# A change to a kernel

A Trainium2 kernel in Tile. Each change is traced through the code before it is run; then its result is given, and at the end why.

## The inputs

From the reference program:

~~~python
D_MODEL = 1024
BATCH = 1
SEQ = 2048
DEPTH = 1
DEC_BATCH = 8
DEC_SEQ = 8
PAST_LEN = 16384
PAGE_SIZE = 128
N_META = 16
D_CONV = D_MODEL
CONV_W = 31
D_POOL = D_MODEL
POOL_WINDOWS = (2, 4, 8, 16)
N_POOL_GROUPS = len(POOL_WINDOWS)
POOL_GC = D_POOL // N_POOL_GROUPS
POOL_MAX = max(POOL_WINDOWS)
D_FF = ((8 * D_MODEL // 3 + 127) // 128) * 128
FFN_CONV_W = 3
D_IN = 2 * D_CONV + D_POOL + 2 * D_MODEL
EPS = 1e-6
kernel_name = "hybrid_conformer_pool_convffn_decoder_step"
_first_inputs = setup_inputs
_narrow_inputs = setup_inputs
~~~

The reference program's inputs, by name, type and shape:

~~~text
x_prompt: float32 [1, 2048, 1024]
x_sample: float32 [8, 8, 1024]
state_conv: float32 [1, 8, 30, 1024]
state_pool: float32 [1, 8, 15, 1024]
state_ffn: float32 [1, 8, 2, 5632]
meta_tokens: float32 [16, 1024]
norm1_g: float32 [1, 1024]
w_in: float32 [1, 1024, 5120]
conv_dw: float32 [1, 31, 1024]
conv_b: float32 [1, 1024]
ln_g: float32 [1, 1024]
ln_b: float32 [1, 1024]
w_conv_out: float32 [1, 1024, 1024]
w_pool: float32 [1, 4, 256, 256]
pool_scale: float32 [1, 1024]
w_out: float32 [1, 1024, 1024]
norm2_g: float32 [1, 1024]
w_up: float32 [1, 1024, 5632]
ffn_dw: float32 [1, 3, 5632]
w_down: float32 [1, 2816, 1024]
final_g: float32 [1024]
~~~

## The kernel

This version passes the check below. Parts that the changes do not touch are left out, as marked.

~~~python
import sys
from contextlib import ExitStack
import concourse.bass as bass
import concourse.tile as tile
from concourse import mybir
from concourse._compat import with_exitstack
F32 = mybir.dt.float32
F32R = mybir.dt.float32r
I32 = mybir.dt.int32
AF = mybir.ActivationFunctionType
ALU = mybir.AluOpType
P = 128
D = 1024
KC = D // P
F = 2816
FC = F // P
CW = 31
HC = CW - 1
WINS = (2, 4, 8, 16)
HP = 15
NS = 8
TS = 8
NSAMP = NS * TS
N_META = 16
SEQ = 2048
# ... lines 26 to 37 stand in the diff
O_N1, O_N2, O_FG, O_CB, O_LG, O_LB, O_PS, O_DW = 0, 8, 16, 24, 32, 40, 48, 56
O_FD = O_DW + KC * CW
# ... lines 40 to 63 stand in the diff
        self.log = {}
        self.ring = {}
    @staticmethod
    def span(ap):
        return ap.offset, ap.offset + 1 + sum((n - 1) * s for s, n in ap.ap[1:])
    def over(self, ap):
        lo, hi = self.span(ap)
        return [v for (a, b), v in self.log.get(ap.tensor.name, {}).items() if a < hi and lo < b]
    def ready(self, ap, eng=None):
        return max((v[0][0] + (LATE if v[0][1] != eng else 0.0) for v in self.over(ap)), default=0.0)
    def put(self, eng, cost, outs, ins, late=0.0):
# ... lines 75 to 84 left out
    def alloc(self, tag, bufs, ap):
        ring = self.ring.setdefault(tag, [])
        if len(ring) >= bufs:
            old = self.log.get(ring[-bufs], {})
            end = max((max(v) for v in old.values()), default=(0.0, ""))
            self.log.setdefault(ap.tensor.name, {})[self.span(ap)] = [end, (0.0, "")]
        ring.append(ap.tensor.name)
        return ap
class Unit:
# ... lines 94 to 99 stand in the diff
@with_exitstack
def trunk(ctx: ExitStack, tc: tile.TileContext, A, O):
    nc = tc.nc
    cpool = ctx.enter_context(tc.tile_pool(name="cpool", bufs=1))
# ... lines 104 to 110 stand in the diff
        uid[0] += 1
        return f"{s}_{uid[0]}"
    def S(cols, dt=F32, what="s"):
        assert cols <= S_COLS
        t = spool.tile([P, cols], dt, tag="s", name=nm(what))
        held.append(t)
        return t
    held = []
    def room(k):
        def ok():
            held[:] = [t for t in held if sys.getrefcount(t) > 3]
            return len(held) + k <= S_SLOTS - RESERVE
# ... lines 123 to 129 stand in the diff
            n *= d
        return n
    def tt(out, a, b, op):
        nc.vector.tensor_tensor(out=out, in0=a, in1=b, op=op)
        pace.put("dve", size(out) / 0.96 + 68 + 60 * (b.space == bass.MemoryType.PSUM), [out], [a, b])
    def stt(out, a, s, b, op0, op1):
        nc.vector.scalar_tensor_tensor(out=out, in0=a, scalar=s, in1=b, op0=op0, op1=op1)
        fixed = (68 if isinstance(s, float) else 129) + SMALL * (size(out) < 128)
        pace.put("dve", size(out) / 0.96 + fixed, [out], [a, b])
    def ts(out, a, s1, s2, op0, op1=None):
        if op1 is None:
            nc.vector.tensor_scalar(out=out, in0=a, scalar1=s1, scalar2=None, op0=op0)
        else:
            nc.vector.tensor_scalar(out=out, in0=a, scalar1=s1, scalar2=s2, op0=op0, op1=op1)
        pace.put("dve", size(out) / 1.92 + 130, [out], [a])
    def act(out, a, func, **kw):
        nc.scalar.activation(out, a, func, **kw)
        ptr = sum(not isinstance(v, float) for v in kw.values())
        pace.put("act", size(out) / 1.2 + 93 + 93 * ptr + 51 * (a.space == bass.MemoryType.PSUM), [out], [a])
    def pcopy(out, a):
        nc.gpsimd.tensor_copy(out, a)
        pace.put("pool", 220.0, [out], [a])
    def load(out, src):
        nc.sync.dma_start(out=out, in_=src)
        pace.put("dma", size(out) * P * 4 / 340.0, [out], [], late=2000.0)
    def store(dst, src):
        nc.sync.dma_start(out=dst, in_=src)
        pace.put("dma", size(src) * P * 4 / 340.0, [], [src], late=2000.0)
    def mm(out, lhsT, rhs, start, stop, rate=1.0):
        nc.tensor.matmul(out, lhsT=lhsT, rhs=rhs, start=start, stop=stop)
        pace.put("pe", size(out) * rate / 2.4 + 2.5, [out], [lhsT, rhs])
    cst = cpool.tile([P, NCST], F32, tag="cst", name="cst")
    half = cpool.tile([P, O_FD - O_LG], F32, tag="half", name="half")
    ones = cpool.tile([P, P], F32, tag="ones", name="ones")
    ahist = cpool.tile([P, KC, HC], F32, tag="ahist", name="ahist")
    phist = cpool.tile([P, KC, HP], F32, tag="phist", name="phist")
    hhist = [cpool.tile([P, KC, 2], F32R, tag=f"hhist{i}", name=f"hhist{i}") for i in range(2)]
    uhist = cpool.tile([P, 2 * FC, 2], F32, tag="uhist", name="uhist")
    def col(o):
# ... lines 169 to 208 stand in the diff
            wsplits[j] = Task(("w", j), w_split(j))
            wstate["split"] += 1
    def w_ahead(i, first):
        w_start(first)
        split_upto(min(i + SURE, first + LEAD - 1))
    def split_upto(i):
        for j in sorted(wsplits):
            if j <= i:
# ... lines 217 to 259 stand in the diff
        ts(q, m, 0.375, 1.25, ALU.mult, ALU.add)
        tt(q, q, m, ALU.mult)
        stt(r, q, 1.875, r, ALU.add, ALU.mult)
# ... lines 263 to 281 stand in the diff
            q = None
            if c < KC:
                s = yield from src(c)
                yield from room(1)
                q = S(n)
                act(q, s, AF.Square)
                del s
            if prev is not None:
                yield at(prev)
                if acc is None:
                    acc = prev
# ... lines 293 to 296 left out
    def x_load(b, c, c0=0, c1=None):
        c1 = WIDTHS[b] if c1 is None else c1
        x = S(c1 - c0)
        load(x, A["x"][c, :, COL0[b] + c0 : COL0[b] + c1])
        return x
    def staggered(first):
        prev = None
        for c in range(KC + 1):
            cur = None
            if c < KC:
                cur = first(c)
                if not isinstance(cur, tuple):
                    cur = yield from cur
            if prev:
                x, hi, lo = prev
                yield at(hi)
                tt(lo, x, hi.bitcast(F32), ALU.subtract)
# ... lines 314 to 333 stand in the diff
        yield from room(3)
        xs = [x_load(b, c) for c in range(2)]
        def src(c):
            x = xs.pop(0)
            if c + 2 < KC:
# ... lines 339 to 342 left out
    def h_make(b, last):
        while ("rstd1", b) not in R:
            yield "cond", lambda: ("rstd1", b) in R
        W, r = WIDTHS[b], R["rstd1", b]
        xs = []
        h = []
        R["h", b] = h
        def first(c):
            while len(xs) + c < min(c + AHEAD, KC):
                yield from room(1)
                xs.append(x_load(b, len(xs) + c))
            x = xs.pop(0)
            yield at(x)
            stt(x, x, col(O_N1 + c), r, ALU.mult, ALU.mult)
            yield from room(2)
            hi, lo = S(W, F32R), S(W, F32R)
            act(hi, x, AF.Copy)
            h.append((hi, lo))
            return x, hi, lo
        yield from staggered(first)
        if last:
            del R["rstd1", b]
    def past(b, key, c, rows, src, bufs):
        if NPB[b] == WIDTHS[b]:
            return None
        def pre():
            t = mpool.tile([P, NS, rows + TS], F32, tag=key, name=nm(key), bufs=bufs)
# ... lines 370 to 412 stand in the diff
            acc = odd if k % 2 else o
            stt(acc, s[:, :, k : k + TS], col(O_DW + c * CW + k), acc, ALU.mult, ALU.add)
            if k % 2:
                yield
        tt(o, o, odd, ALU.add)
        R["sc", c] = o
    def conv_pair(b, c):
# ... lines 420 to 431 stand in the diff
            k = CW - 1
            act(cv[:, :n], a[:, k : k + n], AF.Identity, scale=hcol(O_DW + cc * CW + k), bias=col(O_CB + cc))
            if n != WIDTHS[b]:
                act(cv[:, n:].rearrange("p (a c) -> p a c", a=NS), R.pop(("sc", cc)), AF.Copy)
            yield at(cv)
# ... lines 437 to 440 left out
    def conv_norm(b):
        W = WIDTHS[b]
# ... lines 443 to 447 left out
        acc = None
        for c in range(KC):
            cv = yield from sums(c)
            if c == 1:
                yield from room(1)
                acc = S(W)
                tt(acc, R["cv", b, 0], cv, ALU.add)
            elif c:
                tt(acc, acc, cv, ALU.add)
        yield at(acc)
        ps = rsums(acc, W)
        del acc
# ... lines 460 to 466 stand in the diff
            cv = R["cv", b, c]
            tt(cv, cv, mu, ALU.subtract)
            yield
# ... lines 470 to 476 stand in the diff
    def silu(b):
        W = WIDTHS[b]
        R["s", b] = []
        stage = {}
        for c in range(KC + 2):
            if c < KC:
                ok = lambda: R.get(("cvn", b), 0) > c
# ... lines 484 to 486 left out
                cv = R.pop(("cv", b, c))
# ... lines 488 to 492 left out
            if 0 < c <= KC:
                cv, t = stage.pop(c - 1)
                yield at(cv)
                stt(t, t, 1.0, cv, ALU.add, ALU.mult)
                hi, lo = S(W, F32R), S(W, F32R)
# ... lines 498 to 500 left out
            if c > 1:
                t, hi, lo = stage.pop(c - 2)
                yield at(hi)
                tt(lo, t, hi.bitcast(F32), ALU.subtract)
                R["s", b].append((hi, lo))
# ... lines 506 to 524 stand in the diff
            cur, step, L = u, 1, u.shape[-1]
            while step < WINS[g]:
                if len(u.shape) == 2:
                    nxt = S(L)
                else:
                    nxt = mpool.tile(list(u.shape), F32, tag="pu2", name=nm("uw"), bufs=2)
                lo = 2 * step - 1
                tt(nxt[..., lo:L], cur[..., lo:L], cur[..., lo - step : L - step], ALU.add)
                cur, step = nxt, 2 * step
# ... lines 534 to 542 left out
        if b == 0:
            e = mpool.tile([P, 16], F32, tag="e", name=nm("e"), bufs=2)
            tt(e, cur[:, HP : HP + 16], cst[:, O_IC + 16 * g : O_IC + 16 * g + 16], ALU.mult)
            tt(pf[:, :16], e, u[:, HP : HP + 16], ALU.subtract)
        hi, lo = S(W, F32R), S(W, F32R)
        act(hi, pf, AF.Copy)
        yield at(hi)
        tt(lo, pf, hi.bitcast(F32), ALU.subtract)
# ... lines 551 to 574 stand in the diff
        yield at(hi)
        tt(lo, q, hi.bitcast(F32), ALU.subtract)
        R.setdefault(("m", b), []).append((hi, lo))
    def x_again(b):
# ... lines 579 to 677 stand in the diff
        o = S(KC * HC).rearrange("p (a c) -> p a c", a=KC)
        act(o, ahist, AF.Copy, scale=0.5)
        store(O["conv_p"], o)
        store(O["pool_p"], phist)
        del o
        ok = lambda: R.get("uhist") == 2 * FC
        while not ok():
            yield "cond", ok
        store(O["ffn_p"], uhist)
    units = []
# ... lines 688 to 695 stand in the diff
            u.joined = True
    def add_task(name, gen, start=0, after=()):
# ... lines 698 to 711 stand in the diff
            ps = box.pop()
# ... lines 713 to 768 stand in the diff
            box = []
            def mmf(w):
# ... lines 771 to 788 stand in the diff
            if k == 2:
                mark["mid", b] = len(units)
# ... lines 791 to 901 stand in the diff
            add_task(("cv", b + 1), conv_norm(b + 1), after=[("sc", c) for c in range(KC)] if b + 1 == SBLK else ())
    add_task(("hist",), histories(), mark["WO", NBLK - 1])
    now = {"i": 0}
    def step(t, force=False):
        if not force and t.cond is not None and t.cond[0] != "at" and not t.cond[1]():
            return False
        t.cond = None
        try:
            y = next(t.gen)
        except StopIteration:
            t.done = True
            return True
        t.cond = y
        if force and y is not None and y[0] == "cond" and not y[1]():
            raise RuntimeError(f"{t.name} can't be forced")
        return True
    posts = []
    def wait(t):
        return t.cond[1] if t.cond is not None and t.cond[0] == "at" else 0.0
    def under_way():
# ... lines 922 to 928 stand in the diff
    def force(name):
        t = tasks[name]
        for other in t.after:
            force(other)
        free = pace.free
        while not t.done:
            if wait(t) <= free["dve"]:
# ... lines 936 to 938 left out
            if any(wait(o) <= free["dve"] and step(o) for o in live):
                continue
            o = min([t] + [o for o in live if free["dve"] < wait(o)], key=wait)
            free["dve"] = wait(o)
# ... lines 943 to 948 left out
    def drip():
        free = pace.free
        while free["dve"] < free["pe"] - SLACK:
# ... lines 952 to 955 left out
            if any(wait(t) <= free["dve"] and step(t) for t in live):
                continue
            soon = [t for t in live if free["dve"] < wait(t) < free["pe"] - SLACK]
            if not soon:
                break
            t = min(soon, key=wait)
            free["dve"] = wait(t)
            step(t)
# ... lines 964 to 977 stand in the diff
        i = 0
        while i < len(units):
            now["i"] = i
            e = i + 1
            while e < len(units) and units[e].joined:
                e += 1
            group = units[i:e]
            needs = [name for u in group for name in u.needs]
            flush(0 if group[0].wait or any(not tasks[name].done for name in needs) else 1)
            if i == 0:
                force(needs[0])
                act(half, cst[:, O_LG:O_FD], AF.Copy, scale=0.5)
# ... lines 990 to 996 stand in the diff
                    drip()
            for u in group:
                posts.append(Task("post", u.post()))
            if e < len(units):
# ... lines 1001 to 1007 left out
_OUTS = {
# ... lines 1009 to 1016 left out
def kernel(**inputs):
# ... lines 1018 to 1020 left out
    I = {k: np.asarray(v) for k, v in inputs.items()}
    def cols(v):
        return v.reshape(-1, P).T
# ... lines 1024 to 1032 left out
    samp = I["x_sample"].reshape(NSAMP, D)
# ... lines 1034 to 1038 left out
    cst = np.concatenate(
        [
            cols(I["norm1_g"][0]), cols(I["norm2_g"][0]), cols(I["final_g"]), cols(I["conv_b"][0]),
            cols(I["ln_g"][0]), cols(I["ln_b"][0]), cols(I["pool_scale"][0]),
            I["conv_dw"][0].reshape(CW, KC, P).transpose(2, 1, 0).reshape(P, KC * CW),
            I["ffn_dw"][0].reshape(3, 2 * FC, P).transpose(2, 1, 0).reshape(P, 2 * FC * 3),
# ... lines 1045 to 1052 left out
        "w_in": wtiles(I["w_in"][0]),
        "w_co": wtiles(I["w_conv_out"][0]),
        "w_out": wtiles(I["w_out"][0]),
        "w_up": wtiles(I["w_up"][0]),
        "w_dn": wtiles(I["w_down"][0]),
# ... lines 1058 to 1064 left out
    A = {k: nc.dram_tensor(f"in_{k}", v.shape, mybir.dt.from_np(v.dtype), kind="ExternalInput").ap() for k, v in arrays.items()}
    O = {k: nc.dram_tensor(f"out_{k}", s, F32, kind="ExternalOutput").ap() for k, s in _OUTS.items()}
# ... lines 1067 to 1084 left out
~~~

## The check

Each version is built for the chip and then run in the instruction-level simulator with its race detector on. The run must end, and the outputs must be finite and agree with the reference within bounds. A version can fail by a data race, a semaphore race, a deadlock, NaN or inf, wrong values, a read of memory that it has not written, or a refusal by the build. The simulator fills memory that was never written with NaN and refuses most reads of bytes that still belong to an earlier tile. Tile gives a tile its slot at its first write; tiles of one tag take their slots in the order in which the code first writes them, while other ready work may be reordered; a deadlock over slots is found when the kernel is built.

## Change 1, to the kernel above

~~~diff
--- before.py
+++ after.py
@@ -26,12 +26,11 @@
 NP_ALL = N_META + SEQ
 EPS = 1e-6
 MAGIC = float(0x5F3759DF)
-NBLK = 3
-SBLK = 2
+NBLK = 5
+SBLK = NBLK - 1
 TOT = NP_ALL + NSAMP
-_W = TOT // NBLK // 4 * 4
-WIDTHS = [_W + 4 * (i >= NBLK - (TOT - NBLK * _W) // 4) for i in range(NBLK)]
-assert sum(WIDTHS) == TOT and all(w % 4 == 0 for w in WIDTHS)
+WIDTHS = [424, 426, 426, 426, 426]
+assert sum(WIDTHS) == TOT and all(w % 2 == 0 for w in WIDTHS)
 COL0 = [sum(WIDTHS[:i]) for i in range(NBLK)]
 NPB = [w - (NSAMP if i == SBLK else 0) for i, w in enumerate(WIDTHS)]
 WMAX = max(WIDTHS)
@@ -40,24 +39,21 @@
 O_IC = O_FD + 2 * FC * 3
 O_ID = O_IC + 4 * 16
 NCST = O_ID + P
-S_SLOTS = 52
+S_SLOTS = 76
 S_COLS = max(HC + WMAX, WMAX + 2)
-W_BUFS = 4
-RAW_BUFS = 2
+W_BUFS = 5
+RAW_BUFS = 3
+PS_BUFS = 8
 F_GROUPS = (6, 5, 5, 6)
-LEAD = 4
+LEAD = W_BUFS
 SURE = 2
 LATE = 130.0
 AHEAD = 4
-RESERVE = 3
+RESERVE = 4
 SLACK = 200.0
 SMALL = 16
 JOIN = 3
-LAST_GROUPS = (8, 7, 7)
-OWN = 4
 POOL_ORDER = (1, 0, 3, 2)
-BOTH, FIRST, SECOND = (0, 1), (0,), (1,)
-SPLIT = (FIRST, SECOND)
 class Pace:
     def __init__(self):
         self.free = dict(pe=0.0, dve=0.0, act=0.0, pool=0.0, dma=0.0)
@@ -94,6 +90,11 @@
     def __init__(self, w, mm, post, needs, wait):
         self.w, self.mm, self.post, self.needs, self.wait = w, mm, post, needs, wait
         self.joined = False
+class Weight:
+    def __init__(self, key, src):
+        self.key, self.src, self.n = key, src, src.shape[1]
+        self.raw = self.hi = self.lo = None
+        self.known = self.again = False
 class Task:
     def __init__(self, name, gen):
         self.name, self.gen, self.done, self.cond, self.start, self.after = name, gen, False, None, 0, ()
@@ -104,7 +105,8 @@
     spool = ctx.enter_context(tc.tile_pool(name="spool", bufs=S_SLOTS))
     wpool = ctx.enter_context(tc.tile_pool(name="wpool", bufs=W_BUFS))
     mpool = ctx.enter_context(tc.tile_pool(name="mpool", bufs=2))
-    ppool = ctx.enter_context(tc.tile_pool(name="ppool", bufs=4, space=bass.MemoryType.PSUM))
+    ppool = ctx.enter_context(tc.tile_pool(name="ppool", bufs=PS_BUFS, space=bass.MemoryType.PSUM))
+    dpool = ctx.enter_context(tc.tile_pool(name="dpool", bufs=1, space=bass.MemoryType.DRAM))
     pace = Pace()
     uid = [0]
     def nm(s):
@@ -123,7 +125,7 @@
         if not ok():
             yield "room", ok
     def PSUM():
-        return pace.alloc("ps", 4, ppool.tile([P, 2, 512], F32, tag="ps", name=nm("ps")))
+        return pace.alloc("ps", PS_BUFS, ppool.tile([P, 512], F32, tag="ps", name=nm("ps")))
     def size(ap):
         n = 1
         for d in ap.shape[1:]:
@@ -169,40 +171,47 @@
         return cst[:, o : o + 1]
     def hcol(o):
         return half[:, o - O_LG : o - O_LG + 1]
-    def hw(b):
-        return WIDTHS[b] // 2
-    def cols(b, ts_):
-        return ts_[0] * hw(b), (ts_[-1] + 1) * hw(b)
-    def sb(ap, b, ts_):
-        c0, c1 = cols(b, ts_)
-        return ap[:, c0:c1].rearrange("p (a c) -> p a c", a=len(ts_))
-    def ps_of(ps, b, ts_, off=0):
-        return ps[:, : len(ts_), off : off + hw(b)]
     R = {}
     wq = []
+    kept = {}
     wsplits = {}
-    wstate = {"load": 0, "split": 0, "done": 0}
+    wstate = {"load": 0, "split": 0, "done": 0, "first": 0}
     def w_loads():
-        while wstate["load"] < min(len(wq), wstate["done"] + RAW_BUFS):
-            src, n = wq[wstate["load"]][:2]
-            raw = pace.alloc("raw", RAW_BUFS, wpool.tile([P, n], F32, tag="raw", name=nm("raw"), bufs=RAW_BUFS))
-            load(raw, src)
-            wq[wstate["load"]].append(raw)
+        while True:
+            i = wstate["load"]
+            if i >= min(len(wq), wstate["done"] + RAW_BUFS, wstate["first"] + LEAD):
+                break
+            q = wq[i]
+            n = q.n
+            q.raw = pace.alloc("raw", RAW_BUFS, wpool.tile([P, n], F32, tag="raw", name=nm("raw"), bufs=RAW_BUFS))
+            load(q.raw, q.src)
+            q.lo = pace.alloc("wl", W_BUFS, wpool.tile([P, n], F32R, tag="wl", name=nm("wl")))
+            q.known = q.key in kept
+            if q.known:
+                load(q.lo.bitcast(F32), kept[q.key])
             wstate["load"] += 1
     def w_split(i):
-        while len(wq[i]) < 3:
-            yield "cond", lambda: len(wq[i]) > 2
-        n, raw = wq[i][1], wq[i][2]
-        wh = pace.alloc("wh", W_BUFS, wpool.tile([P, n], F32R, tag="wh", name=nm("wh")))
-        wl = pace.alloc("wl", W_BUFS, wpool.tile([P, n], F32R, tag="wl", name=nm("wl")))
-        wq[i].append((wh, wl))
-        yield "at", max(pace.ready(wh), pace.ready(raw))
-        act(wh, raw, AF.Copy)
-        yield at(wh)
-        tt(wl, raw, wh.bitcast(F32), ALU.subtract)
+        q = wq[i]
+        while q.raw is None:
+            yield "cond", lambda: q.raw is not None
+        q.hi = pace.alloc("wh", W_BUFS, wpool.tile([P, q.n], F32R, tag="wh", name=nm("wh")))
+        yield "at", max(pace.ready(q.hi), pace.ready(q.raw))
+        act(q.hi, q.raw, AF.Copy)
+        if not q.known:
+            yield at(q.hi)
+            tt(q.lo, q.raw, q.hi.bitcast(F32), ALU.subtract)
+            if q.again:
+                stores.append(q)
+        q.raw = None
         wstate["done"] += 1
         w_loads()
+        if len(stores) > 1 or (stores and q.known):
+            p = stores.pop(0)
+            kept[p.key] = dpool.tile([P, p.n], F32, tag=f"keep_{len(kept)}", name=f"keep_{len(kept)}")
+            store(kept[p.key], p.lo.bitcast(F32))
+    stores = []
     def w_start(first):
+        wstate["first"] = first
         w_loads()
         while wstate["split"] < min(len(wq), first + LEAD):
             j = wstate["split"]
@@ -217,43 +226,35 @@
                 t = wsplits.pop(j)
                 while not t.done:
                     step(t, True)
-    def gemm(ps, w, pairs, rng, woff=0):
+    def gemm(ps, w, pairs, c0, c1, woff=0):
         wh, wl = w
         last = len(pairs) - 1
         for k, (xh, xl) in enumerate(pairs):
             w0 = woff + k * P
-            for i, (c0, c1) in enumerate(rng):
-                o = ps[:, i, : c1 - c0]
-                mm(o, wl[:, w0 : w0 + P], xh[:, c0:c1], k == 0, False)
-                mm(o, wh[:, w0 : w0 + P], xl[:, c0:c1], False, False)
-                mm(o, wh[:, w0 : w0 + P], xh[:, c0:c1], False, k == last)
+            o = ps[:, : c1 - c0]
+            mm(o, wl[:, w0 : w0 + P], xh[:, c0:c1], k == 0, False)
+            mm(o, wh[:, w0 : w0 + P], xl[:, c0:c1], False, False)
+            mm(o, wh[:, w0 : w0 + P], xh[:, c0:c1], False, k == last)
             yield
-    def rng(b, ts_, halo=0):
-        h = hw(b)
-        return [(t * h, (t + 1) * h + halo) for t in ts_]
     def at(ap):
         return "at", pace.ready(ap)
     def rsums(acc, n):
-        ps = PSUM()
-        k = 1 if n <= 512 else 2
-        for t in range(k):
-            mm(ps[:, t, : n // k], ones, acc[:, t * (n // k) : (t + 1) * (n // k)], True, True, 4.0)
-        return ps[:, :k, : n // k]
+        ps = PSUM()[:, :n]
+        mm(ps, ones, acc[:, :n], True, True, 4.0)
+        return ps
     def rstd_ps(src, n):
         acc = yield from sumsq(src, n)
         yield at(acc)
-        halves = 1 if n <= 512 else 2
-        h = n // halves
-        cuts = [(t, c) for t in range(halves) for c in [*range(0, h - P + 1, P)] + [h - P] * (h % P > 0)]
+        cuts = [*range(0, n - P + 1, P)] + [n - P] * (n % P > 0)
         k = len(cuts)
         ps = PSUM()
-        for j, (t, c) in enumerate(cuts):
-            mm(ps[:, 0, j : j + 1], acc[:, t * h + c : t * h + c + P], ones[:, :1], True, True, 64.0)
+        for j, c in enumerate(cuts):
+            mm(ps[:, j : j + 1], acc[:, c : c + P], ones[:, :1], True, True, 64.0)
         del acc
         yield at(ps)
         w = mpool.tile([P, 4, 6], F32, tag="rs", name=nm("rs"), bufs=3)
         v, r, m, q = (w[:, i, :k] for i in range(4))
-        ts(v, ps[:, 0, :k], EPS, None, ALU.add)
+        ts(v, ps[:, :k], EPS, None, ALU.add)
         ts(r.bitcast(I32), v.bitcast(I32), -0.5, MAGIC, ALU.mult, ALU.add)
         tt(m, r, r, ALU.mult)
         stt(m, m, -1.0, v, ALU.mult, ALU.mult)
@@ -263,19 +264,17 @@
         tt(m, r, r, ALU.mult)
         stt(m, m, -0.5, v, ALU.mult, ALU.mult)
         stt(r, m, 1.5, r, ALU.add, ALU.mult)
-        for j, (t, c) in enumerate(cuts):
-            mm(ps[:, t, c : c + P], w[:, 1, j : j + 1].to_broadcast([P, P]), cst[:, O_ID : O_ID + P], True, True, 4.0)
+        for j, c in enumerate(cuts):
+            mm(ps[:, c : c + P], w[:, 1, j : j + 1].to_broadcast([P, P]), cst[:, O_ID : O_ID + P], True, True, 4.0)
         yield at(ps)
-        return ps[:, :halves, :h]
+        return ps[:, :n]
     def rstd_of(src, n):
         ps = yield from rstd_ps(src, n)
         yield from room(1)
         out = S(n)
-        act(wide(out, ps), ps, AF.Copy)
+        act(out, ps, AF.Copy)
         yield at(out)
         return out
-    def wide(x, ps):
-        return x.rearrange("p (a c) -> p a c", a=ps.shape[1])
     def sumsq(src, n):
         acc, prev = None, None
         for c in range(KC + 1):
@@ -314,20 +313,21 @@
                 del x, hi, lo
             prev = cur
             yield
-    def norm1_first(ts_):
-        c0, c1 = cols(0, ts_)
-        xs = [x_load(0, c, c0, c1) for c in range(KC)]
+    def norm1_first():
+        xs = [x_load(0, c) for c in range(KC)]
         yield at(xs[0])
         def src(c):
             yield
             return xs[c]
-        r = yield from rstd_of(src, c1 - c0)
-        if ts_[0] == 0:
-            R["h", 0] = [(S(WIDTHS[0], F32R), S(WIDTHS[0], F32R)) for _ in range(KC)]
+        r = yield from rstd_of(src, WIDTHS[0])
+        h = R["h", 0] = []
         def first(c):
-            stt(xs[c], xs[c], col(O_N1 + c), r, ALU.mult, ALU.mult)
-            act(R["h", 0][c][0][:, c0:c1], xs[c], AF.Copy)
-            return xs[c], *(x[:, c0:c1] for x in R["h", 0][c])
+            x = xs[c]
+            stt(x, x, col(O_N1 + c), r, ALU.mult, ALU.mult)
+            hi, lo = S(WIDTHS[0], F32R), S(WIDTHS[0], F32R)
+            act(hi, x, AF.Copy)
+            h.append((hi, lo))
+            return x, hi, lo
         yield from staggered(first)
     def norm1_rstd(b):
         W = WIDTHS[b]
@@ -370,43 +370,34 @@
             load(t, A[src][c])
             R[key, c] = t
         return pre
-    def gate_post(b, c, ts_, ps):
-        if ts_[0] == 0:
-            R["t", b, c] = S(WIDTHS[b])
-        act(sb(R["t", b, c], b, ts_), ps_of(ps, b, ts_), AF.Tanh, scale=0.5)
+    def gate_post(b, c, ps):
+        W = WIDTHS[b]
+        R["t", b, c] = S(W)
+        act(R["t", b, c], ps[:, :W], AF.Tanh, scale=0.5)
         yield
-    def value_post(b, c, ts_, ps):
-        n, h, t = NPB[b], hw(b), R["t", b, c]
-        if ts_[0] == 0:
-            a = S(HC + n)
-            pcopy(a[:, :HC], ahist[:, c, :])
-            R["a", b, c] = [a, None, 0]
-        a = R["a", b, c][0]
-        if n == WIDTHS[b]:
-            stt(sb(a[:, HC:], b, ts_), sb(t, b, ts_), 1.0, ps_of(ps, b, ts_), ALU.add, ALU.mult)
-        else:
+    def value_post(b, c, ps):
+        W, n, t = WIDTHS[b], NPB[b], R.pop(("t", b, c))
+        a = S(HC + n)
+        pcopy(a[:, :HC], ahist[:, c, :])
+        stt(a[:, HC:], t[:, :n], 1.0, ps[:, :n], ALU.add, ALU.mult)
+        if n != W:
             s = R["sa", c]
-            stt(a[:, HC : HC + h], t[:, :h], 1.0, ps[:, 0, :h], ALU.add, ALU.mult)
-            stt(a[:, HC + h : HC + n], t[:, h:n], 1.0, ps[:, 1, : n - h], ALU.add, ALU.mult)
             new = t[:, n:].rearrange("p (a c) -> p a c", a=NS)
-            stt(new, new, 1.0, ps[:, 1, n - h : h].rearrange("p (a c) -> p a c", a=NS), ALU.add, ALU.mult)
+            stt(new, new, 1.0, ps[:, n:W].rearrange("p (a c) -> p a c", a=NS), ALU.add, ALU.mult)
             ts(s[:, :, HC:], new, 0.5, None, ALU.mult)
             store(O["conv_s"][c], s)
-            R["a", b, c][1] = 1
-        if ts_[-1] == 1:
-            pcopy(ahist[:, c, :], a[:, n : n + HC])
-            R["a", b, c][2] = 1
-            del R["t", b, c]
+        pcopy(ahist[:, c, :], a[:, n : n + HC])
+        R["a", b, c] = a
         yield
     def sample_conv(c):
-        ok = lambda: R.get(("a", SBLK, c), (0, 0, 0))[1]
+        ok = lambda: ("a", SBLK, c) in R
         while not ok():
             yield "cond", ok
         s = R.pop(("sa", c))
         o = mpool.tile([P, NS, TS], F32, tag="sc", name=nm("sc"), bufs=KC)
         k = CW - 1
         act(o, s[:, :, k : k + TS], AF.Identity, scale=col(O_DW + c * CW + k), bias=col(O_CB + c))
-        odd = mpool.tile([P, NS, TS], F32, tag="sc2", name=nm("sc2"), bufs=1)
+        odd = mpool.tile([P, NS, TS], F32, tag="sc2", name=nm("sc2"), bufs=KC)
         ts(odd, s[:, :, 1 : 1 + TS], col(O_DW + c * CW + 1), None, ALU.mult)
         yield at(o)
         for k in [0, *range(2, CW - 1)]:
@@ -420,12 +411,12 @@
         n = NPB[b]
         both = []
         for cc in (c, c + 1):
-            ok = lambda cc=cc: R.get(("a", b, cc), (0, 0, 0))[2] and (n == WIDTHS[b] or ("sc", cc) in R)
+            ok = lambda cc=cc: ("a", b, cc) in R and (n == WIDTHS[b] or ("sc", cc) in R)
             while not ok():
                 yield "cond", ok
         yield from room(2)
         for cc in (c, c + 1):
-            a = R.pop(("a", b, cc))[0]
+            a = R.pop(("a", b, cc))
             cv = S(WIDTHS[b])
             R["cv", b, cc] = cv
             both.append((cc, a, cv))
@@ -460,7 +451,7 @@
         yield at(ps)
         yield from room(1)
         mu = S(W)
-        act(mu.rearrange("p (a c) -> p a c", a=2), ps, AF.Copy)
+        act(mu, ps, AF.Copy)
         def src(c):
             if c == 0:
                 yield at(mu)
@@ -470,7 +461,7 @@
             return cv
         ps = yield from rstd_ps(src, W)
         for c in range(KC):
-            cv = wide(R["cv", b, c], ps)
+            cv = R["cv", b, c]
             tt(cv, cv, ps, ALU.mult)
             R["cvn", b] = c + 1
             yield
@@ -506,19 +497,16 @@
                 del t, hi, lo
             yield
     def pool_post(b, c, ps):
-        W, h, n = WIDTHS[b], hw(b), NPB[b]
+        W, n = WIDTHS[b], NPB[b]
         samp = n != W
         g = c // 2
         u = S(HP + n)
         pcopy(u[:, :HP], phist[:, c, :])
+        act(u[:, HP:], ps[:, :n], AF.Copy)
         if samp:
             us = R.pop(("su", c))
-            act(u[:, HP : HP + h], ps[:, 0, :h], AF.Copy)
-            act(u[:, HP + h : HP + n], ps[:, 1, : n - h], AF.Copy)
-            act(us[:, :, HP:], ps[:, 1, n - h : h].rearrange("p (a c) -> p a c", a=NS), AF.Copy)
+            act(us[:, :, HP:], ps[:, n:W].rearrange("p (a c) -> p a c", a=NS), AF.Copy)
             store(O["pool_s"][c], us)
-        else:
-            act(sb(u[:, HP:], b, BOTH), ps_of(ps, b, BOTH), AF.Copy)
         pcopy(phist[:, c, :], u[:, n : n + HP])
         yield at(u)
         def window(u):
@@ -551,24 +539,24 @@
         R["p", b, c] = (hi, lo)
     def wp_post(b, c, ps):
         q = S(WIDTHS[b])
-        act(sb(q, b, BOTH), ps_of(ps, b, BOTH), AF.Copy, scale=hcol(O_PS + c))
+        act(q, ps[:, : WIDTHS[b]], AF.Copy, scale=hcol(O_PS + c))
         R["pb", b, c] = q
         yield
     def gb_post(b, c, ps):
         t = S(WIDTHS[b])
-        act(sb(t, b, BOTH), ps_of(ps, b, BOTH), AF.Tanh, scale=0.5)
+        act(t, ps[:, : WIDTHS[b]], AF.Tanh, scale=0.5)
         yield at(t)
         q = R["pb", b, c]
         stt(q, t, 1.0, q, ALU.add, ALU.mult)
     def ga_post(b, c, ps):
         t = S(WIDTHS[b])
-        act(sb(t, b, BOTH), ps_of(ps, b, BOTH), AF.Tanh, scale=0.5)
+        act(t, ps[:, : WIDTHS[b]], AF.Tanh, scale=0.5)
         R["ta", b, c] = t
         yield
     def co_post(b, c, ps):
         W = WIDTHS[b]
         t, q = R.pop(("ta", b, c)), R.pop(("pb", b, c))
-        stt(sb(t, b, BOTH), sb(t, b, BOTH), 1.0, ps_of(ps, b, BOTH), ALU.add, ALU.mult)
+        stt(t, t, 1.0, ps[:, :W], ALU.add, ALU.mult)
         stt(q, t, 0.5, q, ALU.mult, ALU.add)
         hi, lo = S(W, F32R), S(W, F32R)
         act(hi, q, AF.Copy)
@@ -579,99 +567,81 @@
         for c in range(KC):
             R["x1", b, c] = x_load(b, c)
         yield
-    def add_post(b, c, ts_, ps, key):
+    def add_post(b, c, ps, key):
         x = R["x1", b, c]
-        tt(sb(x, b, ts_), sb(x, b, ts_), ps_of(ps, b, ts_), ALU.add)
+        tt(x, x, ps[:, : WIDTHS[b]], ALU.add)
         if key:
-            for t in ts_:
-                R[key, b, t] = c + 1
+            R[key, b] = c + 1
         yield
-    def x_part(b, ts_, key):
-        c0, c1 = cols(b, ts_)
+    def x_part(b, key):
         def src(c):
-            ok = lambda: all(R.get((key, b, t), 0) > c for t in ts_)
+            ok = lambda: R.get((key, b), 0) > c
             while not ok():
                 yield "cond", ok
-            x = R["x1", b, c][:, c0:c1]
+            x = R["x1", b, c]
             yield at(x)
             return x
         return src
-    def norm2(b, ts_):
+    def norm2(b):
         W, n = WIDTHS[b], NPB[b]
-        c0, c1 = cols(b, ts_)
-        r = yield from rstd_of(x_part(b, ts_, "x1n"), c1 - c0)
-        if ts_[0] == 0:
-            R["h2", b] = []
+        r = yield from rstd_of(x_part(b, "x1n"), W)
+        R["h2", b] = []
         def first(c):
             yield from room(3)
-            t = S(c1 - c0)
-            stt(t, R["x1", b, c][:, c0:c1], col(O_N2 + c), r, ALU.mult, ALU.mult)
-            if ts_[0] == 0:
-                pair = S(W + 2, F32R), S(W + 2, F32R)
-                for i in range(2):
-                    pcopy(pair[i][:, :2], hhist[i][:, c, :])
-                R["h2", b].append(pair)
-            hi, lo = (x[:, 2 + c0 : 2 + c1] for x in R["h2", b][c])
+            t = S(W)
+            stt(t, R["x1", b, c], col(O_N2 + c), r, ALU.mult, ALU.mult)
+            pair = S(W + 2, F32R), S(W + 2, F32R)
+            for i in range(2):
+                pcopy(pair[i][:, :2], hhist[i][:, c, :])
+            R["h2", b].append(pair)
+            hi, lo = (x[:, 2:] for x in pair)
             act(hi, t, AF.Copy)
             return t, hi, lo
         yield from staggered(first)
-        if ts_[-1] == 1 and b + 1 < NBLK:
+        if b + 1 < NBLK:
             for c in range(KC):
                 for i in range(2):
                     pcopy(hhist[i][:, c, :], R["h2", b][c][i][:, n : n + 2])
-    def up_conv(b, m, ts_, ps, t):
-        W, h, n = WIDTHS[b], hw(b), NPB[b]
+    def up_conv(b, m, ps, t):
+        W, n = WIDTHS[b], NPB[b]
         w = [col(O_FD + 3 * m + k) for k in range(3)]
-        o = sb(t, b, ts_)
-        act(o, ps_of(ps, b, ts_, 2), AF.Copy, scale=w[2])
-        samp = n != W and ts_[-1] == 1
+        act(t, ps[:, 2 : 2 + W], AF.Copy, scale=w[2])
+        samp = n != W
         if samp:
             us = R.pop(("sf", m))
-            new = ps[:, len(ts_) - 1, 2 + n - h : 2 + h].rearrange("p (a c) -> p a c", a=NS)
-            act(us[:, :, 2:], new, AF.Copy)
+            act(us[:, :, 2:], ps[:, 2 + n : 2 + W].rearrange("p (a c) -> p a c", a=NS), AF.Copy)
         yield at(t)
-        stt(o, ps_of(ps, b, ts_, 1), w[1], o, ALU.mult, ALU.add)
-        stt(o, ps_of(ps, b, ts_, 0), w[0], o, ALU.mult, ALU.add)
+        o = t[:, :n]
+        stt(o, ps[:, 1 : 1 + n], w[1], o, ALU.mult, ALU.add)
+        stt(o, ps[:, 0:n], w[0], o, ALU.mult, ALU.add)
         if samp:
             o = t[:, n:].rearrange("p (a c) -> p a c", a=NS)
-            ts(o, us[:, :, 2:], w[2], None, ALU.mult)
             stt(o, us[:, :, 1 : 1 + TS], w[1], o, ALU.mult, ALU.add)
             stt(o, us[:, :, 0:TS], w[0], o, ALU.mult, ALU.add)
             store(O["ffn_s"][m], us)
-        if b == NBLK - 1 and ts_[-1] == 1:
-            act(uhist[:, m, :], ps[:, len(ts_) - 1, n - h : 2 + n - h], AF.Copy)
+            act(uhist[:, m, :], ps[:, n : 2 + n], AF.Copy)
             R["uhist"] = R.get("uhist", 0) + 1
-    def v_post(b, f, ts_, ps):
-        if ts_[0] == 0:
-            R["v", b, f] = S(WIDTHS[b])
-        yield from up_conv(b, f, ts_, ps, R["v", b, f])
-    def g_post(b, f, ts_, ps):
-        if ts_[0] == 0:
-            R["g", b, f] = S(WIDTHS[b])
-            R["f", b, f] = S(WIDTHS[b], F32R), S(WIDTHS[b], F32R)
-        t, v = R["g", b, f], R["v", b, f]
-        yield from up_conv(b, FC + f, ts_, ps, t)
-        c0, c1 = cols(b, ts_)
-        t, v = t[:, c0:c1], v[:, c0:c1]
+    def v_post(b, f, ps):
+        R["v", b, f] = S(WIDTHS[b])
+        yield from up_conv(b, f, ps, R["v", b, f])
+    def g_post(b, f, ps):
+        W = WIDTHS[b]
+        t, v = S(W), R.pop(("v", b, f))
+        hi, lo = R["f", b, f] = S(W, F32R), S(W, F32R)
+        yield from up_conv(b, FC + f, ps, t)
         act(t, t, AF.Gelu_apprx_tanh)
         yield at(t)
         tt(v, v, t, ALU.mult)
-        hi, lo = (x[:, c0:c1] for x in R["f", b, f])
         act(hi, v, AF.Copy)
         yield at(hi)
         tt(lo, v, hi.bitcast(F32), ALU.subtract)
-        if ts_[-1] == 1:
-            del R["v", b, f], R["g", b, f]
-    def final(b, ts_):
-        c0, c1 = cols(b, ts_)
-        r = yield from (rstd_ps if b == NBLK - 1 and ts_[-1] == 1 else rstd_of)(x_part(b, ts_, "x2n"), c1 - c0)
+    def final(b):
+        r = yield from (rstd_ps if b == NBLK - 1 else rstd_of)(x_part(b, "x2n"), WIDTHS[b])
         for c in range(KC):
-            x = R["x1", b, c][:, c0:c1]
-            o = wide(x, r) if len(r.shape) == 3 else x
-            stt(o, o, col(O_FG + c), r, ALU.mult, ALU.mult)
-            store(O["y"][c, :, COL0[b] + c0 : COL0[b] + c1], x)
-            if ts_[-1] == 1:
-                del R["x1", b, c]
+            x = R.pop(("x1", b, c))
+            stt(x, x, col(O_FG + c), r, ALU.mult, ALU.mult)
+            store(O["y"][c, :, COL0[b] : COL0[b] + WIDTHS[b]], x)
+            del x
             yield
     def histories():
         yield from room(1)
@@ -688,8 +658,8 @@
     tasks = {}
     order = []
     mark = {}
-    def W(src):
-        wq.append([src, src.shape[1]])
+    def W(key, src):
+        wq.append(Weight(key, src))
         return len(wq) - 1
     def join(first):
         for u in units[first + 1 :]:
@@ -698,14 +668,14 @@
         tasks[name] = t = Task(name, gen)
         t.start, t.after = start, after
         order.append(t)
-    def std_unit(w, pairs, b, ts_, post, needs=(), wait=False, halo=0, pre=None, drop=None):
+    def std_unit(w, pairs, b, post, needs=(), wait=False, halo=0, pre=None, drop=None):
         box = []
         def mmf(w):
             if pre:
                 pre()
             ps = PSUM()
             box.append(ps)
-            yield from gemm(ps, w, pairs(), rng(b, ts_, halo))
+            yield from gemm(ps, w, pairs(), 0, WIDTHS[b] + halo)
             if drop:
                 del R[drop]
         def after():
@@ -713,56 +683,19 @@
             yield at(ps)
             yield from post(ps)
         units.append(Unit(w, mmf, after, needs, wait))
-    def gate(b, c, w, nd, ts_=BOTH):
-        std_unit(w, lambda: R["h", b], b, ts_, lambda ps: gate_post(b, c, ts_, ps), nd)
-    def value(b, c, w, nd, ts_=BOTH, drop=False):
-        std_unit(
-            w, lambda: R["h", b], b, ts_, lambda ps: value_post(b, c, ts_, ps), nd,
-            pre=past(b, "sa", c, HC, "st_conv", 3), drop=("h", b) if drop else None,
-        )
-    def w_gate(c):
-        return W(A["w_in"][KC + c])
-    def w_value(c):
-        return W(A["w_in"][c])
-    def G_first(own):
-        halves = [(("h1", 0, FIRST),), (("h1", 0, SECOND),)]
-        ws = [w_gate(0), w_value(0), w_gate(1)]
-        for ts_, nd in zip(SPLIT, halves):
-            i = len(units)
-            gate(0, 0, ws[0], nd, ts_)
-            value(0, 0, ws[1], nd, ts_)
-            join(i)
-            gate(0, 1, ws[2], nd, ts_)
-        n0, n1 = halves[1], (("h1", 1),)
-        value(0, 1, w_value(1), n0)
-        for c in range(2, KC):
-            both = c >= own
-            w = w_gate(c)
-            gate(0, c, w, n0)
-            if both:
-                gate(1, c, w, n1)
-            w = w_value(c)
-            value(0, c, w, n0)
-            if both:
-                value(1, c, w, n1)
-        for c in range(own):
-            gate(1, c, w_gate(c), n1)
-            value(1, c, w_value(c), n1, drop=c == own - 1)
-    def G(b, nd):
-        i = len(units)
-        gate(b, 0, w_gate(0), nd)
-        value(b, 0, w_value(0), nd)
-        gate(b, 1, w_gate(1), nd)
-        join(i)
-        value(b, 1, w_value(1), nd)
-        for c in range(2, KC):
-            gate(b, c, w_gate(c), nd)
-            value(b, c, w_value(c), nd, drop=c == KC - 1)
     def in_unit(b, part, c, post, nd, pre=None, drop=None):
         std_unit(
-            W(A["w_in"][part * KC + c]), lambda: R["h", b], b, BOTH, lambda ps: post(b, c, ps), nd, pre=pre, drop=drop
+            W(("in", part * KC + c), A["w_in"][part * KC + c]), lambda: R["h", b], b, lambda ps: post(b, c, ps), nd,
+            pre=pre, drop=("h", b) if drop else None,
         )
-    def PG(b, nd, ga):
+    def G(b, nd, drop):
+        i = len(units)
+        for c in range(KC):
+            in_unit(b, 1, c, gate_post, nd)
+            in_unit(b, 0, c, value_post, nd, past(b, "sa", c, HC, "st_conv", 3), drop and c == KC - 1)
+        for u in units[i + 1 : i + JOIN]:
+            u.joined = True
+    def PG(b, nd, joined):
         def zp(c):
             in_unit(b, 2, c, pool_post, nd, past(b, "su", c, HP, "st_pool", 3))
         def wp(g):
@@ -771,18 +704,18 @@
                 for d in range(2):
                     ps = PSUM()
                     box.append(ps)
-                    yield from gemm(ps, w, [R["p", b, 2 * g + k] for k in range(2)], rng(b, BOTH), d * 2 * P)
+                    yield from gemm(ps, w, [R["p", b, 2 * g + k] for k in range(2)], 0, WIDTHS[b], d * 2 * P)
                 for k in range(2):
                     del R["p", b, 2 * g + k]
             def post():
                 for d in range(2):
                     yield from wp_post(b, 2 * g + d, box.pop(0))
-            units.append(Unit(W(A["w_pool"][g]), mmf, post, nd, True))
-        i = len(units)
+            units.append(Unit(W(("pool", g), A["w_pool"][g]), mmf, post, nd, True))
+        mark["PG", b] = i = len(units)
         zs = [c for g in POOL_ORDER for c in (2 * g, 2 * g + 1)]
         for k in range(3):
             zp(zs[k])
-        if b:
+        if joined:
             join(i)
         zp(zs[3])
         for k, g in enumerate(POOL_ORDER):
@@ -791,111 +724,105 @@
             if 0 < k < 3:
                 zp(zs[2 * k + 2])
                 zp(zs[2 * k + 3])
-            elif k and ga:
+            elif k:
                 in_unit(b, 3, 0, ga_post, nd)
                 in_unit(b, 3, 1, ga_post, nd)
             wp(g)
             for c in (2 * g, 2 * g + 1):
                 in_unit(b, 4, c, gb_post, nd)
-        if ga:
-            for c in range(2, KC):
-                in_unit(b, 3, c, ga_post, nd, drop=("h", b) if c == KC - 1 else None)
-    def C(b, nd, ga):
+        for c in range(2, KC):
+            in_unit(b, 3, c, ga_post, nd, drop=c == KC - 1)
+    def C(b):
         mark["C", b] = len(units)
         for c in range(KC):
-            if ga:
-                in_unit(b, 3, c, ga_post, nd, drop=("h", b) if c == KC - 1 else None)
             std_unit(
-                W(A["w_co"][c]), lambda: R["s", b], b, BOTH, lambda ps, c=c: co_post(b, c, ps), (("s", b),),
+                W(("co", c), A["w_co"][c]), lambda: R["s", b], b, lambda ps, c=c: co_post(b, c, ps), (("s", b),),
                 drop=("s", b) if c == KC - 1 else None,
             )
-            if not ga and c == 2:
+            if c == 2:
                 join(mark["C", b])
-    def WO(b, parts):
+    def WO(b):
         mark["WO", b] = len(units)
-        for ts_ in parts:
-            for c in range(KC):
-                std_unit(
-                    W(A["w_out"][c]), lambda: R["m", b], b, ts_,
-                    lambda ps, c=c, ts_=ts_: add_post(b, c, ts_, ps, "x1n"), (("x", b),), wait=c == 0,
-                    drop=("m", b) if ts_ == parts[-1] and c == KC - 1 else None,
-                )
-    def up(b, m, w, nd, ts_=BOTH):
+        for c in range(KC):
+            std_unit(
+                W(("out", c), A["w_out"][c]), lambda: R["m", b], b, lambda ps, c=c: add_post(b, c, ps, "x1n"),
+                (("x", b),), wait=c == 0, drop=("m", b) if c == KC - 1 else None,
+            )
+    def up(b, m):
         f = m % FC
         std_unit(
-            w, lambda: R["h2", b], b, ts_, lambda ps: (g_post if m >= FC else v_post)(b, f, ts_, ps), nd, halo=2,
-            pre=past(b, "sf", m, 2, "st_ffn", 3) if ts_[-1] == 1 else None,
-            drop=("h2", b) if m == 2 * FC - 1 and ts_[-1] == 1 else None,
+            W(("up", m), A["w_up"][m]), lambda: R["h2", b], b, lambda ps: (g_post if m >= FC else v_post)(b, f, ps),
+            (("h2", b),), halo=2, pre=past(b, "sf", m, 2, "st_ffn", 3), drop=("h2", b) if m == 2 * FC - 1 else None,
         )
-    def w_up(m):
-        return W(A["w_up"][m])
-    def DN(b, f0, f1, parts=(BOTH,)):
+    def DN(b, f0, f1):
         first = len(units)
-        for ts_ in parts:
-            for c in range(KC):
-                def after(ps, c=c, ts_=ts_):
-                    yield from add_post(b, c, ts_, ps, "x2n" if f1 == FC else None)
-                    if c == KC - 1 and ts_[-1] == 1:
-                        for f in range(f0, f1):
-                            del R["f", b, f]
-                std_unit(
-                    W(A["w_dn"][c][:, f0 * P : f1 * P]), lambda: [R["f", b, f] for f in range(f0, f1)],
-                    b, ts_, after, (), c == 0,
-                )
-                if f1 == FC and c + 1 == JOIN and ts_ == parts[0]:
-                    join(first)
-    def FF(b, parts, last_parts):
-        mark["FF", b] = len(units)
-        ws = [w_up(0), w_up(FC), w_up(1)]
-        for ts_ in parts:
-            i = len(units)
-            for m, w in zip((0, FC, 1), ws):
-                up(b, m, w, (("h2", b, ts_),), ts_)
-            join(i)
-        nd = (("h2", b, parts[-1]),)
+        for c in range(KC):
+            def after(ps, c=c):
+                yield from add_post(b, c, ps, "x2n" if f1 == FC else None)
+                if c == KC - 1:
+                    for f in range(f0, f1):
+                        del R["f", b, f]
+            std_unit(
+                W(("dn", c, f0), A["w_dn"][c][:, f0 * P : f1 * P]), lambda: [R["f", b, f] for f in range(f0, f1)],
+                b, after, (), c == 0,
+            )
+            if f1 == FC and c + 1 == JOIN:
+                join(first)
+    def FF(b, late):
+        mark["FF", b] = i = len(units)
+        for m in (0, FC, 1):
+            up(b, m)
+        join(i)
         f0, pend = 0, None
-        groups = LAST_GROUPS if b == NBLK - 1 else F_GROUPS
-        for gs in groups:
+        for gs in F_GROUPS:
             for f in range(f0, f0 + gs):
                 if f > 1:
-                    up(b, f, w_up(f), nd)
+                    up(b, f)
                 if f:
-                    up(b, FC + f, w_up(FC + f), nd)
+                    up(b, FC + f)
                 if f == f0 and pend:
                     DN(b, *pend)
                     pend = None
             pend = (f0, f0 + gs)
             f0 += gs
         mark["up_end", b] = len(units)
-        DN(b, *pend, last_parts)
-    G_first(OWN)
-    PG(0, (("h1", 0, SECOND),), True)
-    parts = {0: SPLIT, NBLK - 1: SPLIT}
+        if late:
+            return pend
+        DN(b, *pend)
+    H1 = lambda b: (("h1", b),)
+    H1B = lambda b: (("h1b", b),)
+    G(0, H1(0), False)
+    PG(0, H1(0), False)
+    mark["G", 1] = len(units)
+    G(1, H1(1), False)
+    PG(1, H1(1), False)
     for b in range(NBLK):
-        if b:
-            PG(b, (("h1b", b),), False)
-        C(b, (("h1b", b),), b > 0)
-        WO(b, parts.get(b, (BOTH,)))
-        if 0 < b < NBLK - 1:
+        if b > 1:
+            PG(b, H1B(b), True)
+        C(b)
+        WO(b)
+        if b == NBLK - 1:
+            DN(b - 1, *late)
+        elif b:
             mark["G", b + 1] = len(units)
-            G(b + 1, (("h1", b + 1),))
-        FF(b, parts.get(b, (BOTH,)), SPLIT if b == NBLK - 1 else (BOTH,))
-    add_task(("h1", 0, FIRST), norm1_first(FIRST))
-    add_task(("h1", 0, SECOND), norm1_first(SECOND))
+            G(b + 1, H1(b + 1), True)
+        else:
+            mark["G", 2] = len(units)
+        late = FF(b, b == NBLK - 2)
+    add_task(("h1", 0), norm1_first())
     for b in range(NBLK):
         if b + 1 < NBLK:
             add_task(("r1", b + 1), norm1_rstd(b + 1), mark["WO", b] if b else 2)
-            add_task(("h1", b + 1), h_make(b + 1, False), mark["WO", b] if b else 0, [("r1", b + 1)])
+            add_task(("h1", b + 1), h_make(b + 1, b == 0), mark["WO", b] if b else 8, [("r1", b + 1)])
         if b == 0:
             add_task(("cv", 0), conv_norm(0))
-        add_task(("s", b), silu(b), mark["mid", b] if b else mark["C", 0] - 2, [("cv", b)])
+        add_task(("s", b), silu(b), mark["mid", b] if b > 1 else mark["C", b] - 8, [("cv", b)])
         add_task(("x", b), x_again(b), mark["WO", b])
-        for ts_ in parts.get(b, (BOTH,)):
-            add_task(("h2", b, ts_), norm2(b, ts_))
-        for ts_ in SPLIT if b == NBLK - 1 else (BOTH,):
-            add_task(("y", b, ts_), final(b, ts_))
+        add_task(("h2", b), norm2(b))
+        add_task(("y", b), final(b))
         if b + 1 < NBLK:
-            add_task(("h1b", b + 1), h_make(b + 1, True), mark["up_end", b], [("r1", b + 1)])
+            if b:
+                add_task(("h1b", b + 1), h_make(b + 1, True), mark["up_end", b], [("r1", b + 1)])
             if b + 1 == SBLK:
                 for c in range(KC):
                     add_task(("sc", c), sample_conv(c))
@@ -922,7 +849,7 @@
         posts[:] = [t for t in posts if not t.done]
         for j in [j for j in wsplits if wsplits[j].done]:
             del wsplits[j]
-        quiet = any(mark["WO", b] <= now["i"] < mark["FF", b] + 2 for b in parts)
+        quiet = any(mark["WO", b] <= now["i"] < mark["FF", b] + 2 for b in (0, NBLK - 1))
         ws = [wsplits[j] for j in sorted(wsplits)]
         rest = [t for t in order if not t.done and t.start <= now["i"]]
         return posts + ws + [t for t in rest if not (quiet and t.name[0] in ("cv", "sc"))]
@@ -964,14 +891,16 @@
     with tc.manual_schedule():
         nc.gpsimd.memset(ones, 1.0 / D)
         act(ahist[:, 0, :1], ones[:, :1], AF.Gelu_apprx_tanh)
-        step(tasks["h1", 0, FIRST], True)
+        step(tasks["h1", 0], True)
         w_start(0)
         load(cst, A["cst"])
-        step(tasks["h1", 0, SECOND], True)
         nc.gpsimd.memset(ahist, 0.0)
         nc.gpsimd.memset(phist, 0.0)
         for i in range(2):
             nc.gpsimd.memset(hhist[i].bitcast(F32), 0.0)
+        last = {q.key: i for i, q in enumerate(wq)}
+        for i, q in enumerate(wq):
+            q.again = last[q.key] > i
         oldest = [u.w for u in units]
         for i in reversed(range(len(units) - 1)):
             oldest[i] = min(oldest[i], oldest[i + 1])
@@ -990,7 +919,7 @@
             w_ahead(max(u.w for u in group), oldest[i])
             for name in needs:
                 force(name)
-            turns = [u.mm(wq[u.w][3]) for u in group]
+            turns = [u.mm((wq[u.w].hi, wq[u.w].lo)) for u in group]
             while turns:
                 turns = [t for t in turns if next(t, turns) is not turns]
                 if len(group) > 1:
~~~

### Trace

1. The diff by hunk.
- Constants: NBLK 3→5, widths 424 and four of 426, `S_SLOTS` 76, `W_BUFS` 5, `RAW_BUFS` 3, `LEAD` 5, `PS_BUFS` 8.
- `Weight` class; `ppool` holds 8 tiles of `[P, 512]`; new DRAM pool `dpool`.
- `w_loads` now allocates `wl` at load time and, for a known key, loads it from `kept`. `w_split` stores `lo` to DRAM one split later.
- `gemm`, `rsums`, `rstd_ps` use one bank, no halves.
- The posts, `norm1_first`, `norm2`, `final` lose the half split; `sc2` gets `bufs=KC`.
- `up_conv` limits two `stt` to `t[:, :n]` and drops a `ts`.
- Unit order: G0, PG0, G1, PG1, then the loop; the last DN of block 3 moves after WO(4).
- Task list and starts; the prologue sets `q.again`.

2. PSUM. 8 tiles of 512 fp32 are 8 banks of 2 KiB, the whole PSUM according to the Trainium skill, "PSUM — Partial Sum Buffer". The widest output is 426 + 2 = 428 columns, inside one bank. Each `gemm` group has its own tile and `start` only at `k == 0`, so no two groups share written-bits.

3. `rstd_ps` at n = 426: `range(0, 299, 128)` gives 0, 128, 256, plus 298; k = 4 ≤ 6. At 424: 0, 128, 256, 296. The column matmuls each use start and stop, so only bits are cleared and columns 0..3 keep data for `ts(v, ps[:, :k], ...)`. The broadcast matmuls cover 0..426; the overlap 298..384 is overwritten with equal values. `ps[:, :n]` is fully written.

4. SBUF per partition, in bytes. `S_COLS` = 456, 1824 bytes; 76 slots give 138624. Before: 742 columns, 2968 padded to 2976, times 52 = 154752. Weight tiles are at most 1024 columns, 4096 bytes: 3 + 5 + 5 = 13 slots, 53248, against 10 slots, 40960. `sc2` grows by 7 × 256 = 1792. Net: −16128 + 12288 + 1792 = −2048. The total shrinks.

5. `up_conv` in block 4: W = 426, n = 362. `act(t, ps[:, 2 : 2 + W], ..., scale=w[2])` writes all of `t`; its columns 362..426 are `w[2]` times `ps[:, 364:428]`, the same values copied to `us[:, :, 2:]`. So the dropped `ts` is covered, and the prompt `stt` no longer touch those columns. `uhist` reads `ps[:, 362:364]`, the last two prompt tokens given the halo of 2; `samp` holds only for block 4, so the count reaches 44.

6. Keys. `("dn", c, f0)` uses `F_GROUPS` in every block, so a key always has the same width. A full block has 16 + 28 + 8 + 8 + 44 + 32 = 136 weights. Is a key ever marked known before its store? `q.known = q.key in kept`, and `kept[p.key]` is set on the line before `store(...)`, so any load from it is traced after the store. The nearest repeat is G1 at index 44 against index 0, stored at split 1.

7. Operand legality of the `lo` path. `store(kept[p.key], p.lo.bitcast(F32))` is F32 to F32 and `load(q.lo.bitcast(F32), kept[q.key])` likewise. The Trainium skill, "DMA: Bandwidth & Descriptors", says a float32r destination casts and needs GpSimd; the bitcast removes that, so the sync queue is allowed. Both DMAs touch a pool tile, whose write-then-read dependency Tile tracks; the same page warns that queue order alone would not order them. Whether the builder accepts DMA-written bytes as a float32r matmul operand: the Trainium skill does not say.

8. Slot order of `wl`. Loads are bounded by `first + LEAD`, so index i ≤ first + 4 and i − 5 < first, whose matmuls are already traced. First-write order within the tag is the open question: a known weight is written in `w_loads`, an unknown one in `w_split`. At the change from index 43 (unknown) to 44 (known), index 44 loads when done = 42, so its `lo` is written before the `tt` of 42 or 43. Live `wl` tiles still lie in first..first + 4, five at most, so a slot exists for each. The same holds at later changes between new and known keys.

9. The delayed store. `p.lo` of weight j is read at the end of split j + 1, after that split's `w_loads()`. Can load j + 5 be traced before that store and block the sync queue? Load j + 5 needs done ≥ j + 3. Splits j, j + 1 and later ones run as separate tasks, and `done` counts any finished split. For this, three splits past j, without j + 1, would have to finish, while first ≥ j + 1; `split_upto(min(i + SURE, ...))` forces split j + 1 while unit j or earlier is set up. Hence the store precedes it. At the end of an unknown run `stores and q.known` drains the last entry, provided the known split ends after it; otherwise the next known split does.

10. `h` lifetimes. `("h", 0)` is dropped at the end of PG0; `("h", 1)` serves G1 and PG1, made by `h_make(1, True)`, which deletes `rstd1`; `h1b` starts at block 2, added under `if b:`. For b ≥ 2 G drops `h` and `h1b` rebuilds it from `mark["up_end", b - 1]`. `mark["G", 2]` is set at b = 0 and reset at b = 1.

11. Late DN. `FF(3, True)` returns (16, 22); `DN(3, 16, 22)` runs after WO(4). It adds into `R["x1", 3, c]`, still held because `final(3)` waits on `x2n`. History order for `ahist`, `phist`, `hhist` stays block by block.

12. Slot pressure in tag `s`, 76 slots. During G1: `h0` is gone, `pb0` 8, `ta0` 8, `h1` 16, `cv0` 8, `a1`/`cv1` 8: about 48. At the end of PG1: `pb` and `ta` of both blocks 32, `h1` 16, `cv1` 8, and `silu(0)` turning 8 `cv0` into 16: 72 plus transients. `silu(0)` starts 8 units before C(0). The printed `S(W, F32R)` pair in `silu` has its guard left out; `room` stops at 72, and `ga_post` takes one slot unguarded. This is close to 76. Around PG4: `x1` of block 3 8, `f` 12, `h4` 16, `pb` 8, `ta` 8, `cv`/`s` up to 16: 68. Close too, under the limit. The scheduler lines 943 to 948, 952 to 955 and 1001 to 1007 are left out.

13. `norm1_first` holds 8 `xs`, `r` and 16 halves, 25 slots. `R["h", 0]` is complete before use, since `force(needs[0])` runs the task out. `sample_conv` tests `("a", 4, c)`, which `conv_pair` pops only after `("sc", cc)` exists.

14. Weighing. No fault follows from the printed lines. The riskiest new access is the reload of `q.lo` from `kept`, closed by `q.known = q.key in kept` with the store traced first. Remaining possibilities: a slot deadlock near 76 live `s` tiles, or a builder check on the float32r tile written by DMA or on matmul widths not divisible by 4. The forecast is a pass.

Verdict before the run: it passes the check (chance of passing: 57 in 100).

### Result

The version passed the check. It also gave the right result on a Trainium2 chip.

## Why change 1 passed

A near version deadlocked:

~~~text
DeadlockException: Deadlock detected!
Tile sc2_3322_19698 (needed by I-19699, InstTensorScalarPtr from kernel.py::143) is waiting for a slot of tag 'sc2' of pool 'mpool' (bufs=1); all of that tag's slots are held by sc2_3320_19694.
If the tiles on a line above must be live at the same time, raise bufs= for their tag or give some of them another tag.
  line 996, in kernel: with tile.TileContext(nc) as tc:
~~~

From that version to this one:

~~~diff
--- before.py
+++ after.py
@@ -398,5 +398,5 @@
         k = CW - 1
         act(o, s[:, :, k : k + TS], AF.Identity, scale=col(O_DW + c * CW + k), bias=col(O_CB + c))
-        odd = mpool.tile([P, NS, TS], F32, tag="sc2", name=nm("sc2"), bufs=1)
+        odd = mpool.tile([P, NS, TS], F32, tag="sc2", name=nm("sc2"), bufs=KC)
         ts(odd, s[:, :, 1 : 1 + TS], col(O_DW + c * CW + 1), None, ALU.mult)
         yield at(o)
~~~

The fragile place is tag `sc2`. Eight `sample_conv` tasks exist. Each writes `odd` with `ts(odd, ...)`, then stops at `yield at(o)`, where the stepping loops may start another task. The tile stays live through 14 `stt` on `odd` (k = 3, 5, …, 29) and `tt(o, o, odd, ALU.add)`, all on VectorE.

The rule comes from the message: tiles of one tag that are live together need a slot each. With `bufs=1`, `sc2_3322_19698` waited for the slot held by `sc2_3320_19694`. The names lie two apart, which fits one `sc` tile between them, so two tasks started back to back. I-19699, likely the second task's `ts`, was traced before the remaining readers of the first `odd`. The whole trace stands under `tc.manual_schedule()`, which makes each engine issue its instructions in the order written, so those readers stand behind the waiting write and the slot is never freed.

`bufs=KC` gives eight slots to eight tasks, so no interleaving can wait on this tag.

The kernel before change 1 passed with `bufs=1`. There each task likely finished before the next one's condition held, with wider blocks spacing the `value_post` calls; the deciding scheduler lines are left out. Values of `bufs` between 1 and 8: not run.

The trace in hindsight. The pass was forecast without testing the line that secured it: step 1 listed `sc2`, step 4 counted its bytes, and step 13 never asked whether two `odd` tiles are live together. Step 14 ranked the `kept` reload first.

Step 9 is false in "three splits past j": splits 0..j give done = j + 1, so two more reach j + 3. Its conclusion still holds through `first ≥ j + 1`.

Step 12 rested on left-out scheduler lines, step 7 on unknown builder behaviour. The result settles, for this traced order, the 76 `s` slots, the delayed store, DMA-written float32r operands and width 426; the chip run gave right values too.

To carry over. When a change reorders or re-times generator tasks under `tc.manual_schedule()`, check each tag whose tile is written before a `yield` and read after it: count the tasks that can hold such a tile at once and compare with `bufs`.
